# A change to a kernel

A Trainium2 kernel in raw Bass for eight cores. Each change is traced through the code before it is run; then its result is given, and at the end why.

## The inputs

From the reference program:

~~~python
D_MODEL = 1024
BATCH = 32
SEQ = 256
DEPTH = 1
DEC_BATCH = 8
DEC_SEQ = 1024
PAST_LEN = 256
GRID_W = 64
N_HEADS = 8
N_KV_HEADS = 2
HEAD_DIM = 64
GROUP = N_HEADS // N_KV_HEADS
ATTN_W = N_HEADS * HEAD_DIM
KV_W = N_KV_HEADS * HEAD_DIM
WINDOW = 128
ATTN_SCALE = HEAD_DIM ** -0.5
ROPE_BASE = 10000.0
ROPE_PAIRS_AXIS = HEAD_DIM // 4
D_RNN = 512
N_RNN_BLOCKS = 8
RNN_BLOCK = D_RNN // N_RNN_BLOCKS
CONV_W = 4
CONV_LEFT = 2
RG_C = 8.0
D_MIX = ATTN_W + D_RNN
D_IN = ATTN_W + 2 * KV_W + 2 * D_RNN
N_MOD = 6
PEER_HEADS = 8
N_KEYS = 128
N_EXPERTS = N_KEYS * N_KEYS
PEER_DQ = 256
PEER_TOPK = 16
PEER_BLOCK = 128
EPS = 1e-6
def setup_inputs(seed: int = 0) -> dict:
    key = jax.random.key(seed)
    ks = jax.random.split(key, 32)
    f32 = jnp.float32
    nrm = lambda k, shape, s: jax.random.normal(k, shape, f32) * s
    a0 = jax.random.uniform(ks[13], (DEPTH, 2, D_RNN), f32, 0.9, 0.999)
    sig = a0 ** (1.0 / RG_C)
    rg_lambda = jnp.log(sig) - jnp.log1p(-sig)
    return {
        "x_prompt": nrm(ks[0], (BATCH, SEQ, D_MODEL), 1.0),
        "x_sample": nrm(ks[1], (DEC_BATCH, DEC_SEQ, D_MODEL), 1.0),
        "cache_k": nrm(ks[2], (DEC_BATCH, DEPTH, PAST_LEN, N_KV_HEADS, HEAD_DIM), 1.0),
        "cache_v": nrm(ks[3], (DEC_BATCH, DEPTH, PAST_LEN, N_KV_HEADS, HEAD_DIM), 1.0),
        "state_rnn": nrm(ks[4], (DEC_BATCH, DEPTH, 2, D_RNN), 0.5),
        "c": nrm(ks[5], (DEC_BATCH, D_MODEL), 1.0),
        "c_ctx": nrm(ks[6], (D_MODEL,), 1.0),
        "w_mod": nrm(ks[7], (DEPTH, D_MODEL, N_MOD * D_MODEL), 0.5 * D_MODEL ** -0.5),
        "b_mod": nrm(ks[8], (DEPTH, N_MOD * D_MODEL), 0.02),
        "g_norm_mix": 1.0 + nrm(ks[9], (DEPTH, D_MODEL), 0.1),
        "g_norm_ffn": 1.0 + nrm(ks[10], (DEPTH, D_MODEL), 0.1),
        "w_in": nrm(ks[11], (DEPTH, D_MODEL, D_IN), D_MODEL ** -0.5),
        "conv_w": nrm(ks[12], (DEPTH, CONV_W, D_RNN), CONV_W ** -0.5),
        "conv_b": nrm(ks[14], (DEPTH, D_RNN), 0.02),
        "rg_w_a": nrm(ks[15], (DEPTH, 2, N_RNN_BLOCKS, RNN_BLOCK, RNN_BLOCK), RNN_BLOCK ** -0.5),
        "rg_b_a": nrm(ks[16], (DEPTH, 2, D_RNN), 0.02),
        "rg_w_i": nrm(ks[17], (DEPTH, 2, N_RNN_BLOCKS, RNN_BLOCK, RNN_BLOCK), RNN_BLOCK ** -0.5),
        "rg_b_i": nrm(ks[18], (DEPTH, 2, D_RNN), 0.02),
        "rg_lambda": rg_lambda,
        "attn_sink": nrm(ks[19], (DEPTH, N_HEADS), 0.5),
        "w_out": nrm(ks[20], (DEPTH, D_MIX, D_MODEL), D_MIX ** -0.5),
        "peer_w_query": nrm(ks[21], (DEPTH, D_MODEL, PEER_HEADS, PEER_DQ), D_MODEL ** -0.5),
        "peer_sub_keys": nrm(ks[22], (DEPTH, PEER_HEADS, 2, N_KEYS, PEER_DQ // 2), (PEER_DQ // 2) ** -0.5),
        "peer_u": nrm(ks[23], (DEPTH, N_EXPERTS, D_MODEL), D_MODEL ** -0.5),
        "peer_v": nrm(ks[24], (DEPTH, N_EXPERTS, D_MODEL), PEER_HEADS ** -0.5),
        "g_final": 1.0 + nrm(ks[25], (D_MODEL,), 0.1),
    }
~~~

## The kernel

This version passes the check below. Parts that the changes do not touch are left out, as marked.

~~~python
import numpy as np
from contextlib import ExitStack
import concourse.bass as bass
import concourse.mybir as mybir
from concourse.bass_utils import run_bass_kernel_spmd
F32 = mybir.dt.float32
BF16 = mybir.dt.bfloat16
I32 = mybir.dt.int32
U32 = mybir.dt.uint32
AF = mybir.ActivationFunctionType
ALU = mybir.AluOpType
AX = mybir.AxisListType
NCORES = 8
D = 1024
KC = 8
# ... lines 16 to 22 left out
NEXP = 16384
NG = 4
TPG = 4
TG = TPG * 128
NBLK = 128
GC = 8
NCH = NBLK // GC
LAG = 1
AT_NORM = lambda k: 2 + 6 * k
AT_QUERY = lambda c: 28 + 4 * c
# ... lines 33 to 39 stand in the diff
    def __init__(self, nc, es, at, final):
        self.nc, self.es, self.at, self.final = nc, es, at, final
        self.sem = {}
        self.count = {}
        self.passed = {}
    def _get(self, name):
        if name not in self.sem:
            self.sem[name] = self.es.enter_context(self.nc.semaphore("s_" + name))
            self.count[name] = 0
        return self.sem[name]
    def then_inc(self, inst, name, key=None, by=1):
        inst.then_inc(self._get(name), by)
        self.count[name] += by
        self.at[(name, key)] = self.count[name]
    def wait_ge(self, eng, name, key=None):
        value = self.at[(name, key)] if self.final else self.at.get((name, key), 1)
        if self.passed.get((eng.engine, name), 0) < value:
            eng.wait_ge(self._get(name), value)
            self.passed[(eng.engine, name)] = value
# ... lines 59 to 71 left out
def emit(at, final):
    nc = bass.Bass("TRN2", target_bir_lowering=False)
    def din(name, shape, dt=F32):
        return nc.dram_tensor(name, list(shape), dt, kind="ExternalInput").ap()
    def dout(name, shape, dt=F32):
        return nc.dram_tensor(name, list(shape), dt, kind="ExternalOutput").ap()
# ... lines 78 to 110 left out
    wq16_d = nc.dram_tensor("wq16_scr", [2048, D], BF16, kind="Internal").ap()
    gate_d = nc.dram_tensor("gate_scr", [NG, 16, 128, 128 * 32], BF16, kind="Internal").ap()
    mods_d = nc.dram_tensor("mods_scr", [2, 6144], F32, kind="Internal").ap()
    x1_d = nc.dram_tensor("x1_scr", [2048, D], F32, kind="Internal").ap()
    pe, act, dve, pool, sp = nc.tensor, nc.scalar, nc.vector, nc.gpsimd, nc.sync
    with ExitStack() as es:
        S = Sems(nc, es, at, final)
        def ps(stack, name, shape, dt=F32):
            return stack.enter_context(nc.psum_tensor("pp_" + name, list(shape), dt))
        def sb(stack, name, shape, dt=F32):
            return stack.enter_context(nc.sbuf_tensor("sb_" + name, list(shape), dt))
# ... lines 122 to 130 left out
        sinkT = sb(es, "sinkT", [128, 8])
        esink = sb(es, "esink", [128, 8])
        stT = sb(es, "stT", [128, 8])
        rgs = sb(es, "rgs", [128, 24])
        hb = sb(es, "hb", [128, 16])
        rgtmp = sb(es, "rgtmp", [128, 8])
        Gb = sb(es, "Gb", [128, D])
        SHb = sb(es, "SHb", [128, D])
        GAb = sb(es, "GAb", [128, D])
# ... lines 140 to 151 stand in the diff
            S.then_inc(sp.dma_start(out=fvec[:], in_=fv_d), "c_fvec", by=16)
            S.then_inc(sp.dma_start(out=sinkT[:], in_=sink_d), "c_sink", by=16)
            S.then_inc(sp.dma_start(out=stT[:], in_=stT_d), "c_st", by=16)
            S.then_inc(sp.dma_start(out=cT[:], in_=cT_d), "c_cT", by=16)
            S.then_inc(sp.dma_start(out=bmod2[:], in_=bmod_d.to_broadcast([2, 6144])), "c_bmod", by=16)
            wmod_v = wmod_d.rearrange("(kc p) n -> p kc n", p=128)
            def load_wm(nb):
                if nb >= 4:
                    S.wait_ge(sp, "mods_mm", nb - 4)
                for hf in range(2):
                    S.then_inc(sp.dma_start(out=wm[nb % 4][:, hf * 4:(hf + 1) * 4, :],
                                      in_=wmod_v[:, hf * 4:(hf + 1) * 4, nb * 512:(nb + 1) * 512]),
                         f"wm{nb % 4}", nb, by=16)
            for nb in range(3):
                load_wm(nb)
# ... lines 167 to 173 stand in the diff
                S.then_inc(sp.dma_start(out=mods_d[:, nb * 512:(nb + 1) * 512], in_=mrow[nb % 2][:]),
                     f"mods_out{nb % 2}", nb, by=16)
        def act_mods():
            S.wait_ge(act, "c_sink")
            S.then_inc(act.activation(out=esink[:], in_=sinkT[:], func=AF.Exp), "act_const", "esink")
            S.wait_ge(act, "c_fvec")
            S.then_inc(act.activation(out=rgtmp[:], in_=fvec[:, 36:44], func=AF.Exp, scale=-1.0), "act_const", "exp")
            S.wait_ge(act, "act_const", "exp")
            S.then_inc(act.activation(out=rgtmp[:], in_=rgtmp[:], func=AF.Ln, bias=1.0, scale=1.0), "act_const", "softplus")
            S.wait_ge(act, "c_cT")
            S.then_inc(act.activation(out=sgT[:], in_=cT[:], func=AF.Sigmoid), "act_const", "sgT")
        def dve_mods():
# ... lines 186 to 188 left out
            for nb in range(12):
                S.wait_ge(dve, "mods_mm", nb)
                if nb >= 2:
                    S.wait_ge(dve, f"mods_out{nb % 2}", nb - 2)
                S.then_inc(dve.tensor_tensor(out=mrow[nb % 2][:], in0=psP[nb % 2][0:2, :],
                                       in1=bmod2[:, nb * 512:(nb + 1) * 512], op=ALU.add), "mods_row", nb)
        def pe_mods():
            S.wait_ge(pe, "dve_const", "sT")
            for nb in range(12):
                S.wait_ge(pe, f"wm{nb % 4}", nb)
                if nb >= 2:
                    S.wait_ge(pe, "mods_row", nb - 2)
                for kc in range(KC):
                    mm = pe.matmul(psP[nb % 2][0:2, :], lhsT=sT[:, 2 * kc:2 * kc + 2], rhs=wm[nb % 4][:, kc, :],
                                   start=(kc == 0), stop=(kc == KC - 1))
                S.then_inc(mm, "mods_mm", nb)
        def mods_over(eng):
            S.wait_ge(eng, "mods_out0", 10)
            S.wait_ge(eng, "mods_out1", 11)
        def sp_load_mods(which, stage, ga=True, pro=True):
            base = 0 if stage == "A" else 3 * D
            gsrc = gmix_d if stage == "A" else gffn_d
            def row(off):
                return mods_d[which:which + 1, base + off:base + off + D].to_broadcast([128, D])
            if ga:
                S.then_inc(sp.dma_start(out=GAb[:], in_=row(2 * D)), "m_ga", (stage, which), by=16)
            if pro:
                S.then_inc(sp.dma_start(out=SHb[:], in_=row(0)), "m_sh", (stage, which), by=16)
                S.then_inc(sp.dma_start(out=Gb[:], in_=row(D)), "m_g", (stage, which), by=16)
                S.then_inc(sp.dma_start(out=gtmp[:], in_=gsrc.to_broadcast([128, D])), "m_gt", (stage, which), by=16)
# ... lines 219 to 224 left out
        hm = sb(esA, "hm", [128, KC, 1024], BF16)
# ... lines 226 to 231 left out
        PT = [sb(esA, f"PT{i}", [128, 5, 512], BF16) for i in range(2)]
        xr = sb(esA, "xr", [128, 4, 1036])
        gy = sb(esA, "gy", [128, 4, 1024], BF16)
# ... lines 235 to 243 left out
        w_in = sb(esA, "w_in", [128, KC, D_IN], BF16)
        w_out = sb(esA, "w_out", [128, KC, D], BF16)
        rgw = sb(esA, "rgw", [128, 16, 128])
        wsw = sb(esA, "wsw", [128, KC, 640], BF16)
# ... lines 248 to 259 left out
        xo = [v for buf in (qT, gy) for v in [buf[:].bitcast(F32).rearrange("p a b -> p (a b)")[:, i * D:(i + 1) * D] for i in range(2)]]
        xo += [buf[:, i, :] for buf in (rg_t, rg_g) for i in range(2)]
# ... lines 262 to 264 left out
        def pool_mixer():
            S.then_inc(pool.dma_start(out=identb[:], in_=ident_d), "c_identb", by=16)
            S.wait_ge(pool, "mods_mm", 8)
            win_v = win_d.rearrange("(kc p) n -> p kc n", p=128)
            for kc in range(KC):
                S.then_inc(pool.dma_start(out=w_in[:, kc, :], in_=win_v[:, kc, :]), "w_in", by=16)
            mods_over(pool)
# ... lines 272 to 274 left out
            wsw_v = wsw_d.rearrange("(kc p) n -> p kc n", p=128)
            for kc in range(0, KC, 4):
                S.then_inc(pool.dma_start(out=wsw[:, kc:kc + 4, :], in_=wsw_v[:, kc:kc + 4, :]), "wsw", by=16)
            wout_v = wout_d.rearrange("(kc p) n -> p kc n", p=128)
            for kc in range(KC):
                S.then_inc(pool.dma_start(out=w_out[:, kc, :], in_=wout_v[:, kc, :]), "w_out", by=16)
            S.then_inc(pool.dma_start(out=mask2[:], in_=mask_d.rearrange("p (a b) -> p a b", a=2)), "c_mask", by=16)
            S.then_inc(pool.dma_start(out=ckT[:], in_=ckT_d), "c_ckT", by=16)
            cv_v = cv_d.rearrange("(kt p) (k d) -> p kt k d", p=128, k=2)
            S.wait_ge(pool, "filled", "cvz")
            for kvh in range(2):
                S.then_inc(pool.dma_start(out=cvz[:, :, kvh, 0:64], in_=cv_v[:, :, kvh, :]), "c_cvz", by=16)
# ... lines 287 to 299 stand in the diff
            S.then_inc(pool.dma_start(out=uv16_d[rows, i % 2 * D:(i % 2 + 1) * D], in_=src[rows, :]), f"conv{i // 4}", by=16)
        def load_x(s, tl):
            r = s * 8 + tl
            if r >= NXT:
                S.wait_ge(sp, "xn", ((r - NXT) // 8, (r - NXT) % 8))
            src = xs_d if s else xp_d
# ... lines 306 to 312 stand in the diff
            S.then_inc(sp.dma_start(out=cosT[:], in_=cos_d), "c_cos", by=16)
            S.then_inc(sp.dma_start(out=sinT[:], in_=sin_d), "c_sin", by=16)
            sp_load_mods(0, "A", pro=False)
            for s in range(2):
                if s == 0:
                    for t in range(8):
                        S.wait_ge(sp, "kv", (0, t))
                        S.then_inc(sp.dma_start(out=nk_d[t * 128:(t + 1) * 128, :], in_=kvf[t % 4][:, 0:128]), f"o_kv{t % 4}", ("k", t), by=16)
                        S.then_inc(sp.dma_start(out=nv_d[t * 128:(t + 1) * 128, :], in_=kvf[t % 4][:, 128:256]), f"o_kv{t % 4}", ("v", t), by=16)
                    S.wait_ge(sp, "dve_mod", ("A", 0))
                    S.wait_ge(sp, "xn", (0, 7))
                    sp_load_mods(1, "A", ga=False)
# ... lines 325 to 341 left out
                if s == 0:
                    sp_load_mods(1, "A", pro=False)
# ... lines 344 to 346 left out
        def units(s):
            u = [("xr", nb, ch) for nb in range(2) for ch in range(4)]
            u += [("gy", nb, ch) for nb in range(2) for ch in range(4)]
            for nb in range(2):
                for p in range(5):
                    u += [("q", nb, p)] + ([("qs", nb, p)] if s else [])
# ... lines 353 to 358 left out
        def wait_unit(eng, s, unit):
            what, i, j = unit
            if what == "v":
                S.wait_ge(eng, "kv", (s, i))
            elif what in ("q", "qs"):
                S.wait_ge(eng, "qk", (s, unit))
            else:
                S.wait_ge(eng, what, (s, i, j))
        def main_items(s):
            return [u for u in units(s) if u[0] not in ("xr", "qs")] + [("att", it, 0) for it in range(16)]
        AT_RG = lambda ch: 4 + 9 * ch
        def slots_of(s, b):
            if s == 0:
                return [(i, b // 2 * 2 + i, False) for i in range(2)]
            return [(i, b - 1 + i, False) for i in (0, 2, 1) if 0 <= b - 1 + i < 8] + [(3, 0, True), (4, 1, True)]
# ... lines 374 to 380 stand in the diff
                pe_out(s)
        def pe_unit(s, x):
            what, i, j = units(s)[x]
            if x >= 2:
                wait_unit(pe, s, units(s)[x - 2])
            elif s == 1:
                S.wait_ge(pe, "o_mul", (0, 6, x))
            bank = psP[x % 2]
            if what == "v":
                c0 = 512 if s == 0 else 640
                for kc in range(KC):
                    mm = pe.matmul(bank[:, 0:768 - c0], lhsT=hm[:, kc, i * 128:(i + 1) * 128], rhs=w_in[:, kc, c0:768],
                                   start=(kc == 0), stop=(kc == KC - 1))
            else:
                w = wsw if what == "qs" else w_in
                c0 = {"xr": 768, "gy": 1280, "q": 0, "qs": 0}[what] + j * 128
                for kc in range(KC):
                    mm = pe.matmul(bank[:], lhsT=w[:, kc, c0:c0 + 128], rhs=hm[:, kc, i * 512:(i + 1) * 512],
                                   start=(kc == 0), stop=(kc == KC - 1))
            S.then_inc(mm, "pj", (s, x))
        def pe_scores(s, it):
            b, kvh = it // 2, it % 2
            rows = slice(kvh * 64, kvh * 64 + 64)
            for sl in slots_of(s, b):
                n = score_list(s).index((it, sl))
# ... lines 406 to 409 left out
                S.then_inc(pe.matmul(psS_A[n % 3][:], lhsT=keys[rows, kt * 128:(kt + 1) * 128], rhs=qT[rows, :, b * 128:(b + 1) * 128],
                                     start=True, stop=True), "sc", (s, n))
        def pe_values(s, it):
            b, kvh = it // 2, it % 2
            sls = slots_of(s, b)
            S.wait_ge(pe, "p_exp", (s, score_list(s).index((it, sls[-1]))))
            if s == 1:
                S.wait_ge(pe, "p_mask", it)
            if it >= 2:
                S.wait_ge(pe, "att_o", (s, it - 2))
            for p in range(4):
                for n, (place, kt, cached) in enumerate(sls):
                    vals = cvz if cached else vz
                    mm = pe.matmul(psP[it % 2][:, p * 65:(p + 1) * 65], lhsT=PT[it % 2][:, place, p * 128:(p + 1) * 128],
                                   rhs=vals[:, kt, kvh, :], start=(n == 0), stop=(n == len(sls) - 1))
            S.then_inc(mm, "pv", (s, it))
        def pe_turn(s, b):
# ... lines 427 to 429 left out
            elif s == 1:
# ... lines 431 to 434 left out
        def pe_front(s):
            def turn_in(tl):
                S.wait_ge(pe, "xn", (s, tl))
                if tl >= 2:
                    S.wait_ge(pe, "hm", (s, tl - 2))
                for kc in range(KC):
                    tp = pe.transpose(psSb[tl % 2][:, kc * 128:(kc + 1) * 128], xn[tl % 2][:, kc * 128:(kc + 1) * 128], identb[:])
# ... lines 442 to 445 left out
            S.wait_ge(pe, "hm", (s, 3))
# ... lines 447 to 449 left out
            S.wait_ge(pe, "hm", (s, 7))
# ... lines 451 to 482 left out
        def pe_rg(s):
            for ch in range(4):
                for k, (d, gate) in enumerate([(0, 0), (0, 1), (1, 0), (1, 1)]):
                    yield AT_RG(ch) + k - 1
                    S.wait_ge(pe, "xc", (s, ch))
                    for half in range(2):
                        if k > 0 or ch > 0:
                            S.wait_ge(pe, "rg_tanh", (s, ch, k - 1, half) if k > 0 else (s, ch - 1, 3, half))
                        elif s == 1:
# ... lines 492 to 496 left out
        def pe_out(s):
# ... lines 498 to 500 left out
            for tl in range(8):
                for half in range(2):
                    if tl >= 2:
                        S.wait_ge(pe, "o_mul", (s, tl - 2, half))
                    for mc in range(KC):
                        mix = hm[:, mc, tl * 128:(tl + 1) * 128] if mc < 4 else rnn16[:, mc - 4, tl * 128:(tl + 1) * 128]
                        mm = pe.matmul(out_bank(tl, half)[:], lhsT=mix, rhs=w_out[:, mc, half * 512:(half + 1) * 512],
                                       start=(mc == 0), stop=(mc == KC - 1))
                    S.then_inc(mm, "omm", (s, tl, half))
            if s == 0:
                S.wait_ge(pe, "c_ident")
                S.wait_ge(pe, "rnn", (3, 1))
                S.then_inc(pe.transpose(psT[0:32, 0:128], rnn_o[:].rearrange("p a b c -> p (a b c)"), ident[:]), "rnn_tp")
        def act_stats(xt, st, name, key):
            ss, rt, _ = st
            S.then_inc(act.activation(out=junk_act[:], in_=xt[:], func=AF.Square, accum_out=ss[:]), name + "_ss", key)
# ... lines 517 to 523 stand in the diff
            what, i, j = units(s)[x]
            bank = psP[x % 2]
            S.wait_ge(act, "pj", (s, x))
            cols = slice(i * 512, (i + 1) * 512)
            if what == "xr":
                S.wait_ge(act, *(("xr_pad",) if s else ("filled", "xr")))
                if s == 0:
                    dst, src = xr_seq[:, j, 2 * i:2 * i + 2, 2:258], bank[:].rearrange("p (s t) -> p s t", s=2)
                else:
                    dst, src = xr[:, j, 2 + i * 512:514 + i * 512], bank[:]
                S.then_inc(act.activation(out=dst, in_=src, func=AF.Copy), "xr", (s, i, j))
            elif what == "gy":
                if s == 1:
                    residual_over(act, 0, (2, 3))
                S.then_inc(act.activation(out=gy[:, j, cols], in_=bank[:], func=AF.Gelu_apprx_tanh), "gy", (s, i, j))
            elif what == "q":
                S.then_inc(act.activation(out=kT[:, cols] if j == 4 else qT[:, j, cols], in_=bank[:], func=AF.Copy), "qk", (s, ("q", i, j)))
            elif what == "v":
# ... lines 542 to 547 left out
                S.then_inc(act.activation(out=vz[:, i, :, 0:64], in_=v.rearrange("p (k d) -> p k d", k=2), func=AF.Copy), "kv", (s, i))
        def act_front(s):
            def stats(tl):
                r = s * 8 + tl
                S.wait_ge(act, f"xt{r % NXT}", r)
                if tl >= 2:
                    S.wait_ge(act, "st_rs", (s, tl - 2))
                act_stats(xt[r % NXT], st[tl % 2], "st", (s, tl))
            def hm_copy(tl):
                S.wait_ge(act, "tp", (s, tl))
                S.then_inc(act.activation(out=hm[:, :, tl * 128:(tl + 1) * 128],
# ... lines 559 to 567 stand in the diff
                act_unit(s, x)
                hm_copy(4 + x)
            for x in range(4, 8):
                act_unit(s, x)
            if s == 1:
                S.wait_ge(act, "rnn_tp")
                S.then_inc(act.activation(out=rnn_t[:], in_=psT[0:32, 0:128], func=AF.Copy), "rnn_t")
            rg = Side(act_rg(s))
            for t, item in enumerate(main_items(s)):
                what, i, j = item
                if what == "att":
                    for sl in slots_of(s, i // 2):
                        n = score_list(s).index((i, sl))
                        S.wait_ge(act, "sc", (s, n))
                        if i >= 2:
                            S.wait_ge(act, "pv", (s, i - 2))
# ... lines 584 to 587 left out
                elif not (s == 1 and what == "q"):
# ... lines 589 to 592 left out
        def act_turned(s, b):
            S.wait_ge(act, "ot_tp", (s, b))
            S.then_inc(act.activation(out=hm[:, 0:4, b * 128:(b + 1) * 128],
                                      in_=psTb[:, 0:512].rearrange("p (c t) -> p c t", c=4), func=AF.Copy), "att_h", (s, b))
        def act_rg(s):
            S.wait_ge(act, "dve_const", "hb")
            for ch in range(4):
                for k, (d, gate) in enumerate([(0, 0), (0, 1), (1, 0), (1, 1)]):
# ... lines 601 to 605 left out
                    elif s == 1:
# ... lines 607 to 612 left out
                                                  bias=hb[:, gate * 8 + fi:gate * 8 + fi + 1]), "rg_tanh", (s, ch, k, half))
                    if gate == 1:
                        S.wait_ge(act, "rg_tanh", (s, ch, k - 1, 1))
                        S.then_inc(act.activation(out=rg_t[:, d, :], in_=rg_a[:, d, :], func=AF.Exp, scale=rgs[:, 8 + fi:9 + fi],
                                                  bias=rgs[:, 16 + fi:17 + fi]), "rg_exp", (s, ch, d, 0))
                        S.wait_ge(act, "rg_exp", (s, ch, d, 0))
                        S.then_inc(act.activation(out=rg_a[:, d, :], in_=rg_a[:, d, :], func=AF.Exp, scale=rgs[:, fi:fi + 1],
                                                  bias=rgs[:, fi:fi + 1]), "rg_exp", (s, ch, d, 1))
                yield AT_RG(ch) + 5
# ... lines 622 to 628 stand in the diff
            S.then_inc(dve.tensor_scalar(out=rgs[:, 16:24], in0=rgtmp[:], scalar1=-8.0, scalar2=LN_QUARTER, op0=ALU.mult, op1=ALU.add),
                       "dve_const", "rgsq")
            S.wait_ge(dve, "c_fvec")
            S.then_inc(dve.tensor_scalar(out=hb[:], in0=fvec[:, 20:36], scalar1=0.5, scalar2=None, op0=ALU.mult), "dve_const", "hb")
            for s in range(2):
                dve_front(s)
                dve_out(s)
        def dve_front(s):
            if s == 1:
# ... lines 638 to 640 left out
            dve_load_mods(s, "A")
            S.wait_ge(dve, "m_sh", ("A", s))
            S.wait_ge(dve, "dve_mod", ("A", s))
            for tl in range(8):
# ... lines 645 to 650 left out
                S.then_inc(dve.scalar_tensor_tensor(out=x[:], in0=x[:], scalar=rstd[:, 0:1], in1=Gb[:], op0=ALU.mult, op1=ALU.mult),
                           "xn", ("gain", s, tl))
                S.wait_ge(dve, "xn", ("gain", s, tl))
                if tl >= 2:
                    S.wait_ge(dve, "tp", (s, tl - 2))
                elif s == 1:
                    S.wait_ge(dve, "tp", (0, 6 + tl))
                S.then_inc(dve.tensor_tensor(out=xn[tl % 2][:], in0=x[:], in1=SHb[:], op=ALU.add), "xn", (s, tl))
            if s == 1:
# ... lines 660 to 665 stand in the diff
                what, i, j = item
                if what == "att":
                    if i == 0:
                        dve_mask(s, 0)
                    if i < 15:
                        dve_mask(s, i + 1)
                    dve_att(s, i)
                elif s == 1 and what == "q":
                    x = units(s).index(item)
# ... lines 675 to 678 left out
                    else:
                        S.wait_ge(dve, "pv", (0, 15))
                        residual_over(dve, 0, (0, 1))
                    S.wait_ge(dve, "pj", (s, x))
                    S.then_inc(dve.tensor_tensor(out=rt1[:], in0=psP[x % 2][:], in1=cosT[:, cols], op=ALU.mult), "qk", (s, ("q", i, j)))
                    S.wait_ge(dve, "pj", (s, x + 1))
                    S.then_inc(dve.tensor_tensor(out=rt2[:], in0=psP[(x + 1) % 2][:], in1=sinT[:, cols], op=ALU.mult), "qk", (s, ("qs", i, j)))
                    S.wait_ge(dve, "qk", (s, ("qs", i, j)))
# ... lines 687 to 689 left out
        def dve_mask(s, it):
            if s == 0:
                return
            edge = [sl for sl in slots_of(s, it // 2) if sl[0] in (0, 2)]
            for sl in edge:
                S.wait_ge(dve, "p_exp", (s, score_list(s).index((it, sl))))
                pt = PT[it % 2][:, sl[0], :].rearrange("p (h q) -> p h q", h=4)
                m = dve.tensor_tensor(out=pt, in0=pt, in1=mask2[:, sl[0] // 2, :].unsqueeze(1).to_broadcast([128, 4, 128]), op=ALU.mult)
            S.then_inc(m, "p_mask", it)
        def dve_att(s, it):
            b, kvh = it // 2, it % 2
            S.wait_ge(dve, "act_const", "esink")
            S.wait_ge(dve, "pv", (s, it))
            o = psP[it % 2][:, 0:260].rearrange("p (h x) -> p h x", h=4)
            if it > 0 or s > 0:
                S.wait_ge(dve, "att_o", (s, it - 1) if it > 0 else (0, 15))
            S.then_inc(dve.tensor_tensor(out=den[:], in0=o[:, :, 64], in1=esink[:, kvh * 4:kvh * 4 + 4], op=ALU.add), "den", ("sum", s, it))
            S.wait_ge(dve, "den", ("sum", s, it))
            S.then_inc(dve.reciprocal(out=den[:], in_=den[:]), "den", ("rec", s, it))
            S.wait_ge(dve, "den", ("rec", s, it))
            if b >= 2:
                S.wait_ge(dve, "ot_tp", (s, b - 2))
            elif s == 1:
                S.wait_ge(dve, "ot_tp", (0, 6 + b))
            S.then_inc(dve.tensor_tensor(out=ob[b % 2][:, kvh * 256:(kvh + 1) * 256].rearrange("p (h x) -> p h x", h=4), in0=o[:, :, 0:64],
                                         in1=den[:].unsqueeze(2).to_broadcast([128, 4, 64]), op=ALU.mult), "att_o", (s, it))
        def dve_rg(s):
            S.wait_ge(dve, "c_st")
            for ch in range(4):
# ... lines 719 to 723 left out
                elif s == 1:
# ... lines 725 to 766 left out
                S.wait_ge(dve, "gy", (s, 1, 3))
                if s == 1:
                    S.wait_ge(dve, "omm", (0, 7, 1))
                S.then_inc(dve.tensor_tensor(out=rnn16[:, ch, 0:1024], in0=rg_g[:, 0, :], in1=gy[:, ch, :], op=ALU.mult), "rg_out", (s, ch))
        def dve_out(s):
            S.wait_ge(dve, "m_ga", ("A", s))
# ... lines 773 to 792 left out
        h2T = [sb(esB, f"h2T{i}", [128, KC, TG], BF16) for i in range(2)]
        U = [sb(esB, f"U{i}", [128, KC, 128], BF16) for i in range(4)]
        V = [sb(esB, f"V{i}", [128, GC, 512], BF16) for i in range(3)]
        Wc = [sb(esB, f"Wc{i}", [128, 16, GC, 32], BF16) for i in range(2)]
        gl = [sb(esB, f"gl{i}", [128, 2, TG], BF16) for i in range(2)]
        P = [sb(esB, f"P{i}", [128, GC, TG], BF16) for i in range(2)]
# ... lines 799 to 802 left out
        wq = [sb(esB, f"wq{i}", [128, KC, 128], BF16) for i in range(2)]
# ... lines 804 to 829 left out
        Wst = [sb(esB, f"Wst{i}", [128, 128, 32], BF16) for i in range(2)]
# ... lines 831 to 834 left out
        psR = ps(es, "psR", [128, 512])
        psS = ps(es, "psS", [128, 512])
        psRb = psR[:].bitcast(BF16)
# ... lines 838 to 850 left out
        def passes(block, route, final):
            first = [Side(r) for r in route(0)]
            for h in range(2 * NBLK):
                for r in first:
                    r.run(h)
            for r in first:
                r.run(1 << 30)
            ahead = []
            behind = None
            for n in range(N_ALL + GC):
                g, blk = n // NBLK, n % NBLK
                if blk == 0:
                    for r in ahead:
                        r.run(1 << 30)
                    ahead = [Side(r) for r in route(g + 1)] if g + 1 < NG else []
                    behind = Side(final(g - 1)) if g > 0 else None
                for half in range(2):
                    block(n, half)
                    if behind:
                        behind.run(2 * blk + half)
                    for r in ahead:
                        r.run(2 * blk + half)
            if behind:
                behind.run(1 << 30)
        def x1_tile(g, k):
            return x1t[:] if g else acc[:, k, :]
        def sp_experts():
            mixer_over(sp)
            S.then_inc(sp.dma_start(out=GFb[:], in_=gfin_d.to_broadcast([128, D])), "c_gfb", by=16)
            sp_load_mods(0, "B")
            def load_u(n):
                if n >= 4:
                    S.wait_ge(sp, "umm", n - 4)
                b = n % NBLK
                S.wait_ge(sp, f"conv{b // 16}")
                S.then_inc(sp.dma_start(out=U[n % 4][:], in_=uv16_d[b * 128:(b + 1) * 128, 0:D].rearrange("p (k e) -> p k e", k=KC)),
# ... lines 887 to 892 stand in the diff
                r = (ch % NCH) * GC * 128
                S.wait_ge(sp, f"conv{ch % NCH // 2}")
                S.then_inc(sp.dma_start(out=V[i][:], in_=uv16_d[r:r + GC * 128, D + half * 512:D + (half + 1) * 512]
                                        .rearrange("(b j) d -> j b d", j=128)), f"V{i}", (ch, half), by=16)
            def load_w(ch):
                g = ch // NCH
                if ch >= 2:
                    S.wait_ge(sp, "pm", (ch - 2) * GC + GC - 1)
                for i in range(2):
                    S.wait_ge(sp, f"o_W{i}", (g, 14 + i))
# ... lines 903 to 912 stand in the diff
            for n in range(NG * NBLK):
                if n + 3 < NG * NBLK:
                    load_u(n + 3)
                ch = n // GC
                if n % GC == 1:
                    load_v(ch, 0)
                if n % GC == 5:
                    load_v(ch, 1)
                if n % GC == (6 if (ch + 1) % NCH == 0 else 2) and ch + 1 < NG * NCH:
# ... lines 922 to 931 stand in the diff
            yield 0
            if g == 2:
                S.wait_ge(pool, "h2b", (1, TPG - 1))
                S.wait_ge(pool, "dve_mod", ("B", 0))
                row = mods_d[1:2, 3 * D:6 * D]
                S.then_inc(pool.dma_start(out=SHb[:], in_=row[:, 0:D].to_broadcast([128, D])), "m_sh2", by=16)
                S.then_inc(pool.dma_start(out=Gb[:], in_=row[:, D:2 * D].to_broadcast([128, D])), "m_g2", by=16)
            for k in range(TPG):
                yield max(0, AT_NORM(k) - 3)
                t = g * TPG + k
                if g > 0 and k > 0:
                    S.wait_ge(pool, "h2b", (g, k - 1))
                elif g > 0:
                    S.wait_ge(pool, "h2b", (g - 1, TPG - 1))
                S.then_inc(pool.dma_start(out=x1_tile(g, k), in_=x1_d[t * 128:(t + 1) * 128, :]), f"x1t{k}", g, by=16)
            if g == 0:
# ... lines 948 to 962 stand in the diff
                t = g * TPG + k
                if t > 0:
                    S.wait_ge(pool, "yt", ("add", (t - 1) // TPG, (t - 1) % TPG))
                S.then_inc(pool.dma_start(out=xf[:], in_=x1_d[t * 128:(t + 1) * 128, :]), "xf", (g, k), by=16)
                yield AT_FINAL(k) + 3
                S.wait_ge(pool, "yt", (g, k))
                dst = ys_d[(t - NTP) * 128:(t - NTP + 1) * 128, :] if t >= NTP else yp_d[t * 128:(t + 1) * 128, :]
                S.then_inc(pool.dma_start(out=dst, in_=yt[:]), "o_y", (g, k), by=16)
                if g == 1 and k == TPG - 1:
                    S.wait_ge(pool, "yt", ("ga", g, k))
# ... lines 973 to 979 stand in the diff
                t = g * TPG + k
                S.wait_ge(pe, "c_identb")
                S.wait_ge(pe, "h2b", (g, k))
                if k > 0:
                    S.wait_ge(pe, "h2T", (g, k - 1))
                elif g > 0:
                    S.wait_ge(pe, "ijgT", (g - 1, TPG - 1))
                for kc in range(KC):
                    tp = pe.transpose(psRb[:, kc * 128:(kc + 1) * 128], h2b[t % 2][:, kc * 128:(kc + 1) * 128], identb[:])
# ... lines 989 to 1000 stand in the diff
                query(c)
                yield AT_QUERY(c) + 3
                S.wait_ge(pe, "qc", (g, c))
                if c > 0:
                    S.wait_ge(pe, "scs", (g, c - 1))
                elif g > 0:
                    S.wait_ge(pe, "scs", (g - 1, 15))
                for k in range(TPG):
                    mm = pe.matmul(psS[:, k * 128:(k + 1) * 128], lhsT=qc[c % 2][:, k * 128:(k + 1) * 128], rhs=skT[:, c, :],
                                   start=True, stop=True)
                S.then_inc(mm, "smm", (g, c))
        def pe_hot(g):
            for k in range(TPG):
                yield AT_HOT(k, 0)
# ... lines 1015 to 1019 left out
                for i in range(3):
                    tp = pe.transpose(psR[:, i * 128:(i + 1) * 128], ijg[k % 2][:, i, :], ident[:])
                S.then_inc(tp, "ijgtp", (g, k))
                for b in range(32):
                    yield AT_HOT(k, b // 2) + 3
                    w = (g * TPG + k) * 32 + b
                    S.wait_ge(pe, "hot", (g, k, b // 2))
                    if w >= 2:
                        S.wait_ge(pe, "wev", ((w - 2) // 128, (w - 2) // 32 % TPG, (w - 2) % 32))
                    for tt in range(4):
                        mm = pe.matmul(psW[w % 2][:, tt * 128:(tt + 1) * 128], lhsT=hotB[w // 2 % 2][:, w % 2, :, tt],
                                       rhs=hotA[w // 2 % 2][:, w % 2, :, tt], start=True, stop=True)
                    S.then_inc(mm, "wmm", (g, k, b))
# ... lines 1033 to 1037 left out
        def pe_first(n):
# ... lines 1039 to 1042 left out
            S.wait_ge(pe, "h2T", (g, TPG - 1))
            if n >= 2:
                S.wait_ge(pe, "gelu", n - 2)
            for kc in range(KC):
                mm = pe.matmul(psU[n % 2][:], lhsT=U[n % 4][:, kc, :], rhs=h2T[g % 2][:, kc, :],
                               start=(kc == 0), stop=(kc == KC - 1))
            S.then_inc(mm, "umm", n)
        def pe_second(n):
# ... lines 1051 to 1055 left out
            S.wait_ge(pe, f"V{(2 * ch + cols) % 3}", (ch, cols))
            if piece(n - 2):
                S.wait_ge(pe, "vev", n - 2)
            for b in range(GC):
                mm = pe.matmul(psV[n % 2][:], lhsT=P[ch % 2][:, b, k * 128:(k + 1) * 128], rhs=V[(2 * ch + cols) % 3][:, b, :],
                               start=(b == 0), stop=(b == GC - 1))
            S.then_inc(mm, "vmm", n)
        def pe_experts():
            mixer_over(pe)
            passes(pe_block, lambda g: [pe_route(g), pe_hot(g)], lambda g: iter(()))
        def act_route(g):
            for k in range(TPG):
# ... lines 1068 to 1076 left out
                S.then_inc(act.activation(out=h2T[g % 2][:, :, k * 128:(k + 1) * 128],
                                          in_=psRb.rearrange("p (k t) -> p k t", k=KC), func=AF.Copy), "h2T", (g, k))
            for c in range(16):
                yield AT_QUERY(c) + 1
                S.wait_ge(act, "qmm", (g, c))
                if c >= 2:
                    S.wait_ge(act, "smm", (g, c - 2))
                elif g > 0:
                    S.wait_ge(act, "smm", (g - 1, 14 + c))
                S.then_inc(act.activation(out=qc[c % 2][:], in_=psR[:], func=AF.Copy), "qc", (g, c))
# ... lines 1087 to 1090 left out
                elif g > 0:
# ... lines 1092 to 1117 left out
        def act_hot(g, k):
            yield AT_HOT(k, 0)
            S.wait_ge(act, "ijgtp", (g, k))
            if g * TPG + k > 0:
                S.wait_ge(act, "hot", (g, k - 1, 15) if k > 0 else (g - 1, TPG - 1, 15))
            S.then_inc(act.activation(out=ijgT[:], in_=psR[:, 0:384].rearrange("p (i t) -> p i t", i=3), func=AF.Copy),
                       "ijgT", (g, k))
            for b in range(32):
                yield AT_HOT(k, b // 2) + 3
                w = (g * TPG + k) * 32 + b
                S.wait_ge(act, "wmm", (g, k, b))
                q = w // 8
                if q >= 2:
                    S.wait_ge(act, f"o_W{q % 2}", ((q - 2) // 16, (q - 2) % 16))
# ... lines 1132 to 1137 stand in the diff
                if n >= 4:
                    S.wait_ge(act, "pm", n // 2 * 2 - 3)
                S.then_inc(act.activation(out=gl[n // 2 % 2][:, n % 2, :], in_=psU[n % 2][:], func=AF.Gelu_apprx_tanh), "gelu", n)
        def act_final(g):
            for k in range(TPG):
                yield AT_FINAL(k) + 1
                S.wait_ge(act, "yt", ("add", g, k))
                if g * TPG + k > 0:
                    S.wait_ge(act, "sF_rs", (g, k - 1) if k > 0 else (g - 1, TPG - 1))
                act_stats(yt, stF, "sF", (g, k))
        def act_experts():
            mixer_over(act)
            passes(act_block, lambda g: [act_route(g), act_hots(g)], act_final)
# ... lines 1151 to 1206 left out
        def dve_top(g, k):
# ... lines 1208 to 1211 left out
            elif g > 0:
# ... lines 1213 to 1298 left out
        def dve_hot(g, k):
            for b in range(16):
                yield AT_HOT(k, b) + 1
# ... lines 1302 to 1313 left out
        def dve_block(n, half):
            if half == 0 and n < NG * NBLK and n % 2 == 1:
# ... lines 1316 to 1320 left out
                S.then_inc(dve.tensor_tensor(out=P[ch % 2][:, b - 1:b + 1, :].rearrange("p b (s t) -> p b s t", s=16),
# ... lines 1322 to 1324 left out
            if half == 1 and piece(n):
# ... lines 1326 to 1328 left out
                if ch % NCH == 0:
                    if ch > 0:
                        S.wait_ge(dve, "yt", ("ga", ch // NCH - 1, k))
# ... lines 1332 to 1335 left out
        def dve_final(g):
            for k in range(TPG):
# ... lines 1338 to 1346 left out
                S.then_inc(dve.tensor_tensor(out=yt[:], in0=acc[:, k, :], in1=GAb[:], op=ALU.mult), "yt", ("ga", g, k))
                S.wait_ge(dve, "yt", ("ga", g, k))
# ... lines 1349 to 1356 left out
        def dve_experts():
            mixer_over(dve)
            passes(dve_block, lambda g: [dve_route(g), dve_hots(g)], dve_final)
# ... lines 1360 to 1385 left out
def _consts():
# ... lines 1387 to 1399 left out
    U = (ki <= qi).astype(np.float32)
# ... lines 1401 to 1417 left out
    for ch in range(4):
# ... lines 1419 to 1472 left out
~~~

## The check

Each version is built for the chip and then run in the instruction-level simulator with its race detector on. The run must end, and the outputs must be finite and agree with the reference within bounds. A version can fail by a data race, a semaphore race, a deadlock, NaN or inf, wrong values, a read of memory that it has not written, or a refusal by the build. The simulator fills memory that was never written with NaN and refuses most reads of bytes that still belong to an earlier tile. The race detector takes semaphore waits and drains, with what follows from them, as order. Queue order serves between TensorE's matmuls and transposes, except in the row-tile case below; on another engine it does not order a compute instruction's write after an earlier compute instruction's read, whatever the distance. It also counts as data races, when nothing orders them, two engines on one PSUM bank and 32-partition quadrant, reads included; two matmuls from different row tiles of one tiling mode into one bank and quadrant; and two Pool instructions in which different Q7 cores both read or both write the same 16 partitions, the cores being counted from each operand's start partition. A wait on an engine's compute instruction covers its earlier compute instructions. Most reads of SBUF or PSUM bytes last written under another tensor's name are refused, padding included.

## Change 1, to the kernel above

~~~diff
--- before.py
+++ after.py
@@ -33,7 +33,9 @@
 AT_TOP = lambda k, step: (97, 114, 150, 186)[k] + (step if k == 0 else 2 * step)
 AT_HOT = lambda k, b: (115, 151, 187, 223)[k] + (b * 36 // 16 if k < 3 else b * 19 // 16)
 AT_FINAL = lambda k: 7 + 4 * k
-LATE_CONV = 8
+ROUTE_CONV = 12
+PASS_CONV = 4
+AT_CONV = lambda i: 30 + 40 * i
 NXT = 3
 LN_QUARTER = -2 * 0.6931471805599453
 class Sems:
@@ -140,12 +142,12 @@
         gtmp = sb(es, "gtmp", [128, D])
         junk_act = sb(es, "junk_act", [128, D], BF16)
         es0 = ExitStack()
+        wm = [sb(es0, f"wm{i}", [128, KC, 512]) for i in range(4)]
+        bmod2 = sb(es0, "bmod2", [2, 6144])
+        mrow = [sb(es0, f"rows{i}", [2, 512]) for i in range(2)]
         cT = sb(es0, "cT", [128, 16])
         sgT = sb(es0, "sgT", [128, 16])
         sT = sb(es0, "sT", [128, 16])
-        bmod2 = sb(es0, "bmod2", [2, 6144])
-        wm = [sb(es0, f"wm{i}", [128, KC, 512]) for i in range(4)]
-        mrow = [sb(es0, f"rows{i}", [2, 512]) for i in range(2)]
         es0.close()
         def sp_mods():
             S.then_inc(sp.dma_start(out=ident[:], in_=ident_d), "c_ident", by=16)
@@ -167,7 +169,10 @@
             for nb in range(12):
                 if nb + 3 < 12:
                     load_wm(nb + 3)
-                if nb == 9:
+                if nb == 6:
+                    S.wait_ge(sp, "mods_out0", 2)
+                    S.wait_ge(sp, "mods_out1", 3)
+                    sp_load_mods(0, "A", ga=False)
                     for tl in range(NXT):
                         load_x(0, tl)
                 S.wait_ge(sp, "mods_row", nb)
@@ -287,13 +292,13 @@
             for i in range(2):
                 S.then_inc(pool.dma_start(out=wq16_d[i * 1024:(i + 1) * 1024, :], in_=wq_d[i * 1024:(i + 1) * 1024, :]),
                            "wq_conv", by=16)
-            for i in range(32 - LATE_CONV):
+            for i in range(32 - ROUTE_CONV - PASS_CONV):
                 S.wait_ge(pool, *CONV_AT[i])
                 convert(i)
         CONV_AT = []
         for s in range(2):
-            CONV_AT += [("hm", (s, 7)), ("gy", (s, 1, 0)), ("qk", (s, ("q", 0, 1))), ("qk", (s, ("q", 0, 4))), ("qk", (s, ("q", 1, 3))),
-                        ("kv", (s, 3))] + [("pv", (s, it)) for it in (0, 2, 5, 8, 11, 14)]
+            CONV_AT += [("gy", (s, 1, 0)), ("qk", (s, ("q", 0, 1))), ("qk", (s, ("q", 0, 4))), ("qk", (s, ("q", 1, 3))), ("kv", (s, 3))]
+            CONV_AT += [("pv", (s, it)) for it in (0, 3, 6)]
         def convert(i):
             rows = slice(i // 2 * 1024, (i // 2 + 1) * 1024)
             src = (pu_d, pv_d)[i % 2]
@@ -306,7 +311,6 @@
             S.then_inc(sp.dma_start(out=xt[r % NXT][:], in_=src[tl * 128:(tl + 1) * 128, :]), f"xt{r % NXT}", r, by=16)
         def sp_mixer():
             mods_over(sp)
-            sp_load_mods(0, "A", ga=False)
             S.then_inc(sp.dma_start(out=rgw[:], in_=rgw_d.rearrange("p (a b) -> p a b", a=16)), "c_rgw", by=16)
             for tl in range(NXT, 8):
                 load_x(0, tl)
@@ -374,7 +378,7 @@
         def score_list(s):
             return [(it, sl) for it in range(16) for sl in slots_of(s, it // 2)]
         def pe_mixer():
-            mods_over(pe)
+            S.wait_ge(pe, "mods_row", 11)
             S.wait_ge(pe, "c_identb")
             for s in range(2):
                 pe_front(s)
@@ -517,7 +521,6 @@
             S.wait_ge(act, name + "_ss", key)
             S.then_inc(act.activation(out=rt[:], in_=ss[:], func=AF.Sqrt, scale=1.0 / D, bias=EPS), name + "_rt", key)
         def act_mixer():
-            mods_over(act)
             for s in range(2):
                 act_front(s)
         def act_unit(s, x):
@@ -559,9 +562,11 @@
                                           in_=psSb[tl % 2].rearrange("p (k t) -> p k t", k=KC), func=AF.Copy), "hm", (s, tl))
             stats(0)
             stats(1)
+            S.wait_ge(act, "mods_mm", 11)
             for tl in range(4):
                 stats(tl + 2)
                 hm_copy(tl)
+            mods_over(act)
             for x in range(4):
                 if x < 2:
                     stats(x + 6)
@@ -622,7 +627,6 @@
                 S.wait_ge(act, "rg_b", ("min", s, ch))
                 S.then_inc(act.activation(out=rg_t[:], in_=rg_t[:], func=AF.Sqrt, scale=-1.0, bias=0.25), "rg_sqrt", (s, ch))
         def dve_mixer():
-            mods_over(dve)
             S.wait_ge(dve, "act_const", "softplus")
             S.then_inc(dve.tensor_scalar(out=rgs[:, 0:8], in0=rgtmp[:], scalar1=-4.0, scalar2=None, op0=ALU.mult), "dve_const", "rgs4")
             S.then_inc(dve.tensor_scalar(out=rgs[:, 8:16], in0=rgtmp[:], scalar1=-8.0, scalar2=None, op0=ALU.mult), "dve_const", "rgs8")
@@ -660,6 +664,7 @@
                 S.wait_ge(dve, "c_cos")
                 S.wait_ge(dve, "c_sin")
                 S.wait_ge(dve, "c_mask")
+            mods_over(dve)
             rg = Side(dve_rg(s))
             rg.run(-1)
             for t, item in enumerate(main_items(s)):
@@ -887,6 +892,8 @@
                            f"U{n % 4}", n, by=16)
             def load_v(ch, half):
                 i = (2 * ch + half) % 3
+                if 2 * ch + half < 3:
+                    S.wait_ge(sp, "qmm", (0, 15))
                 if 2 * ch + half >= 3:
                     p = 2 * ch + half - 3
                     S.wait_ge(sp, "vmm", last_piece(p // 2, p % 2))
@@ -903,10 +910,11 @@
                 S.then_inc(sp.dma_start(out=Wc[ch % 2][:].rearrange("p s i t -> p s (i t)"),
                                         in_=gate_d[g, :, :, (ch % NCH) * 256:(ch % NCH) * 256 + 256].rearrange("s j x -> j s x")),
                            f"Wc{ch % 2}", ch, by=16)
+            for i in range(4):
+                S.then_inc(sp.dma_start(out=wq0_buf(i), in_=wq16_d[i * 512:(i + 1) * 512, :].rearrange("(j p) x -> p j x", p=128)),
+                           "wq0all", i, by=16)
             wq_at = {AT_QUERY(c) // 2 - 3: c for c in range(16)}
             S.wait_ge(sp, "wq_conv")
-            for c in range(16):
-                load_wq(0, c)
             for n in range(3):
                 load_u(n)
             load_w(0)
@@ -922,10 +930,16 @@
                     load_w(ch + 1)
                 if n // NBLK + 1 < NG and n % NBLK in wq_at:
                     load_wq(n // NBLK + 1, wq_at[n % NBLK])
+        def wq0_buf(i):
+            buf = V[i] if i < 3 else P[0]
+            return buf[:].rearrange("p b d -> p (b d)").rearrange("p (j x) -> p j x", j=4)
+        def wq_tile(g, c, kc):
+            return wq[c % 2][:, kc, :] if g else wq0_buf(c // 4)[:, c % 4, kc * 128:(kc + 1) * 128]
         def load_wq(g, c):
-            if g * 16 + c >= 2:
-                p = g * 16 + c - 2
-                S.wait_ge(sp, "qmm", (p // 16, p % 16))
+            if c >= 2:
+                S.wait_ge(sp, "qmm", (g, c - 2))
+            elif g > 1:
+                S.wait_ge(sp, "qmm", (g - 1, 14 + c))
             S.then_inc(sp.dma_start(out=wq[c % 2][:], in_=wq16_d[c * 128:(c + 1) * 128, :].rearrange("p (k e) -> p k e", k=KC)),
                        f"wq{c % 2}", (g, c), by=16)
         def pool_route(g):
@@ -948,15 +962,13 @@
                 S.then_inc(pool.dma_start(out=skT[:], in_=skT_d.rearrange("p (a b) -> p a b", a=16)), "c_skT", by=16)
                 S.then_inc(pool.dma_start(out=iota16[:], in_=iota_d.rearrange("p (j x) -> p j x", j=16)), "c_iota", by=16)
                 S.then_inc(pool.dma_start(out=iota128[:], in_=iotab_d.rearrange("p (i t) -> p i t", t=4)), "c_iotab", by=16)
-                for i in range(32 - LATE_CONV, 32):
+                S.wait_ge(pool, "wq0all", 3)
+                for i in range(32 - ROUTE_CONV - PASS_CONV, 32 - PASS_CONV):
                     convert(i)
-        def pool_hot(g):
-            for w in range(16):
-                k, q = w // 4, w % 4
-                yield AT_HOT(k, q * 4 + 3) + 5
-                S.wait_ge(pool, "wev", (g, k, q * 8 + 7))
-                S.then_inc(pool.dma_start(out=gate_d[g, w, :, :], in_=Wst[w % 2][:].rearrange("p i t -> p (i t)")),
-                           f"o_W{w % 2}", (g, w), by=16)
+            if g == 1:
+                for i in range(PASS_CONV):
+                    yield AT_CONV(i)
+                    convert(32 - PASS_CONV + i)
         def pool_final(g):
             for k in range(TPG):
                 yield max(0, AT_FINAL(k) - 8)
@@ -973,7 +985,7 @@
                     S.then_inc(pool.dma_start(out=GAb[:], in_=mods_d[1:2, 5 * D:6 * D].to_broadcast([128, D])), "m_ga2", by=16)
         def pool_experts():
             mixer_over(pool)
-            passes(lambda n, half: None, lambda g: [pool_route(g), pool_hot(g)], pool_final)
+            passes(lambda n, half: None, lambda g: [pool_route(g)], pool_final)
         def pe_route(g):
             for k in range(TPG):
                 yield AT_NORM(k) + 7
@@ -989,12 +1001,12 @@
                 S.then_inc(tp, "h2tp", (g, k))
             S.wait_ge(pe, "c_skT")
             def query(c):
-                S.wait_ge(pe, f"wq{c % 2}", (g, c))
+                S.wait_ge(pe, *((f"wq{c % 2}", (g, c)) if g else ("wq0all", 3)))
                 S.wait_ge(pe, "h2T", (g, TPG - 1))
                 if c > 0:
                     S.wait_ge(pe, "qc", (g, c - 1))
                 for kc in range(KC):
-                    mm = pe.matmul(psR[:], lhsT=wq[c % 2][:, kc, :], rhs=h2T[g % 2][:, kc, :], start=(kc == 0), stop=(kc == KC - 1))
+                    mm = pe.matmul(psR[:], lhsT=wq_tile(g, c, kc), rhs=h2T[g % 2][:, kc, :], start=(kc == 0), stop=(kc == KC - 1))
                 S.then_inc(mm, "qmm", (g, c))
             for c in range(16):
                 yield AT_QUERY(c)
@@ -1132,6 +1144,11 @@
                 t0 = (b % 8) * 4
                 S.then_inc(act.activation(out=Wst[q % 2][:, :, t0:t0 + 4], in_=psW[w % 2][:].rearrange("p (t i) -> p i t", t=4),
                                           func=AF.Copy), "wev", (g, k, b))
+                if b % 8 == 7:
+                    w = k * 4 + b // 8
+                    S.wait_ge(act, "wev", (g, k, b))
+                    S.then_inc(act.dma_start(out=gate_d[g, w, :, :], in_=Wst[w % 2][:].rearrange("p i t -> p (i t)")),
+                               f"o_W{w % 2}", (g, w), by=16)
         def act_block(n, half):
             if half == 0 and n < NG * NBLK:
                 S.wait_ge(act, "umm", n)
~~~

### Trace

1. The hunks, in order.
 - Constants: `ROUTE_CONV`, `PASS_CONV` and `AT_CONV` replace `LATE_CONV`.
 - `es0` layout: `wm` moves first, `cT`, `sgT`, `sT` last.
 - `sp_mods`: at `nb == 6` it waits on `mods_out0`/`mods_out1` and loads `SHb`, `Gb`, `gtmp` and the first `xt` tiles.
 - `pool_mixer` and `CONV_AT`: a new count of early conversions.
 - `sp_mixer`: its prologue load of mods is removed.
 - `pe_mixer`, `act_mixer`, `act_front`, `dve_mixer`: `mods_over` is replaced or moved later.
 - `load_v`: the first three loads wait on `qmm` (0,15).
 - `sp_experts`: four DMAs `wq0all` from `wq16_d` into `V[0..2]` and `P[0]`; the sixteen `load_wq(0, c)` go.
 - `wq0_buf`, `wq_tile`, `load_wq`: new addressing and waits.
 - `pool_route`: waits on `wq0all`, and the last four conversions move to g == 1. `pool_hot` is removed.
 - `query`: takes its weights through `wq_tile`.
 - `act_hot`: the `gate_d` stores, semaphores `o_W0`/`o_W1`, move to the ACT queue.

2. Early mods load. Are columns 0..2047 of row 0 in `mods_d` complete at nb = 6? `mods_out0` key 2 has value 32, and the nb = 4 store also increments that semaphore. Could the nb = 4 store help meet 32 too soon? SP issues it only after `mods_row` 4, and DVE reaches `mods_row` 4 only past `S.wait_ge(dve, f"mods_out{nb % 2}", nb - 2)`, that is, `mods_out0` key 2. So 32 was reached first; `mods_out1` key 3 goes the same way through `mods_row` 5. `SHb` takes columns 0..1023 (nb 0, 1) and `Gb` takes 1024..2047 (nb 2, 3). Later stores touch other columns. `GAb` still loads after `mods_over(sp)`.

3. The `es0` reorder. One `wm` tile is 8*512*4 = 16384 bytes, and `hm` is 8*1024*2 = 16384. ACT writes `hm` after `mods_mm` 11, which is past every PE read of `wm`. Placed first, `wm` takes the bytes under `hm`, provided nothing sizable stands before `hm` in the left-out lines. ACT's writes of `xr`, `gy` and `kT` follow `mods_over(act)`. DVE's front writes `xt` and `xn`, whose addresses are in left-out lines. The printed tiles up to `wsw` sum to 114880 bytes, against 94400 for `es0`, so tiles declared after `wsw` lie clear of it. Where `xt` and `xn` are declared is not shown, and this stays open.

4. PE without `mods_over`. PE's first writes to `psP` must follow DVE's reads of `psP` in `mods_row`. `S.wait_ge(pe, "mods_row", 11)` covers all twelve. PE reads neither `mrow` nor `mods_d`.

5. Conversion counts. 32-12-4 = 16, and `CONV_AT` has 2*(5+3) = 16 entries, so `CONV_AT[15]` exists. Route 0 does 16..27, route 1 does 28..31, making 32. `conv7` receives 28..31, and its final value of 64 is what `load_u` waits for at b ≥ 112.
 Can SP starve there? `load_u(112)` comes at n = 109 of group 0. Pool's route(1) runs alongside pass 0 and its blocking waits before the conversions are `h2b` (0,3) and (1,0..2), which DVE produces around blocks 1 to 10. These need only early U tiles under `conv0`. No cycle.

6. The `gate_d` stores on ACT. At b = 7 of k = 0, w = 0 and q = 0; in general q = 16g + w, so `Wst[w % 2]` is the tile just filled. `S.wait_ge(act, "wev", (g, k, b))` stands before the DMA, so the source is complete. Refilling waits on `o_W{q % 2}` for q-2, which also keeps one store per semaphore in flight. `load_w` still finds keys (g, 14) and (g, 15). ACT may issue DMAs through HWDGE and no cast is made. Reusing `w` is harmless, since it is set anew each trip.

7. Shapes of the new weight buffers. `V[i]` is [128,8,512], flattened to 4096 and split into [128,4,1024]; `P[0]` is [128,8,512], the same. The source rows i*512..i*512+511 as "(j p) x -> p j x" give [128,4,1024]. Query c reads buffer c//4, place c%4, columns kc*128, which are rows c*128.. of `wq16_d`. For c = 15 that is `P[0]` place 3, rows 1920..2047. Operands are bf16 and legal.

8. Reuse of `V` and `P[0]`. `load_v` for indices 0, 1, 2 waits on `qmm` (0,15). DVE's writes to `P[0]` come in pass 0, after its own route 0, which uses scores that follow `smm` (0,15), so after `qmm` (0,15); the exact wait is in left-out lines. `load_wq(1, 0)` and (1, 1) need no wait, since `wq` has no reader in group 0, and later ones wait on `qmm` (1, c-2).

9. Who orders the reads of `wq16_d`? The writers are Pool's two DMAs in `pool_mixer`, `out=wq16_d[i * 1024:(i + 1) * 1024, :]`, each adding 16 to `wq_conv`. SP's new loop is:
 `for i in range(4): S.then_inc(sp.dma_start(out=wq0_buf(i), in_=wq16_d[...]`
 and below it stand `wq_at = ...` and only then `S.wait_ge(sp, "wq_conv")`. In the version before, every read of `wq16_d` came after that wait. Here all four reads, covering rows 0..2047, are issued before it.

10. Could some earlier event give the same order? Pool itself never waits on `wq_conv` in the printed lines; it issues the two DMAs and goes on to `convert`. The Trainium skill's DMA page states that DMAs are not ordered by engine or queue and that the completion semaphore is the ordering an author has. In the printed lines SP waits for no `conv` completion before these reads, and mixer results produced by other engines prove nothing about `wq_conv`. SP's preceding gate is `mixer_over(sp)`, whose body is left out; the kernel's separate `wq_conv` wait after it suggests it does not include that semaphore. `S.wait_ge(pool, "wq0all", 3)` orders Pool after SP's reads, the opposite direction. The late wait still precedes `load_u` but protects no group 0 read.

11. Effect of that. In time the conversion probably lands long before stage B, as the mixer lies between, so the values are likely right. With no semaphore path between the Pool DMA's write and the SP DMA's read of the same DRAM bytes, the detector sees an unordered pair on every schedule.

12. Weighing. The read of `wq16_d` before `wq_conv` is certain from the printed lines unless `mixer_over` covers it. The open point on `xt`/`xn` addresses is weaker, and would be a data race too. No cycle, illegal operand or shape fault was found. The forecast is a data race in DRAM between Pool's `wq_conv` writes and SP's `wq0all` reads.

Verdict before the run: it fails with a data race (chance of passing: 9 in 100).

### Result

The version failed with a data race.

~~~text
RaceCondition: Single-core race (core 0)
READ(wq16_scr) without proper synchronization with prior op WRITE(wq16_scr) that updates s_wq_conv to 16, but this READ only waited on s_wq_conv >= 0. Both are SDMA packets (numbered per (queue, engine) ring, over the whole run, in the order their producers registered them): prior is packets on SWDGE queue 0 (qPoolDynamic) engines 0,1,2,3,4,5,6,7,8,9,10,11,12,13,14,15 (#23 on engine 0); current is packets on HWDGE queue of SP (qSPDynamicHW) engines 0,1,2,3,4,5,6,7,8,9,10,11,12,13,14,15 (#123 on engine 0): different DMA queues, and nothing but a waited semaphore orders packets across queues. Re [cut]
Prior Instruction I-1790 :  PL DMACopy out=[dt.bfloat16@wq16_scr_set:[[16384, 64], [1, 16384]]] in=[dt.float32@w_qt_set:[[16384, 64], [1, 16384]]] queue=qPoolDynamic mode=Copy oob_is_err=True cce_op=AluOpType.bypass single_packet=False ant_dge_precooked=False  update:S[s_wq_conv]+=16
Current Instruction I-244 :  SP DMACopy out=[dt.bfloat16@sb_V0_set:[[4096, 128], [1024, 4], [1, 1024]]] in=[dt.bfloat16@wq16_scr_set:[[1024, 128], [131072, 4], [1, 1024]]] queue=qSPDynamicHW mode=Copy oob_is_err=True cce_op=AluOpType.bypass single_packet=False ant_dge_precooked=True  update:S[s_wq0all]+=16
~~~

## Trying a fix

Steps 9 and 10 found this. The prior write, I-1790, is Pool's conversion into `wq16_d`, which raises `s_wq_conv` to 16. The current read, I-244, is SP's `wq0all` DMA into `V[0]`, which waited only for 0. The message is cut after "Re". A repair has to put SP's existing wait, whose final value is 32, ahead of all four reads.

~~~diff
--- before.py
+++ after.py
@@ -911,9 +911,9 @@
                                         in_=gate_d[g, :, :, (ch % NCH) * 256:(ch % NCH) * 256 + 256].rearrange("s j x -> j s x")),
                            f"Wc{ch % 2}", ch, by=16)
+            S.wait_ge(sp, "wq_conv")
             for i in range(4):
                 S.then_inc(sp.dma_start(out=wq0_buf(i), in_=wq16_d[i * 512:(i + 1) * 512, :].rearrange("(j p) x -> p j x", p=128)),
                            "wq0all", i, by=16)
             wq_at = {AT_QUERY(c) // 2 - 3: c for c in range(16)}
-            S.wait_ge(sp, "wq_conv")
             for n in range(3):
                 load_u(n)
~~~

The wait for `wq_conv` at 32 covers both Pool DMAs, so every read of `wq16_d` follows both writes; the later `load_wq` reads stay behind it on SP. Pool issues both conversions in `pool_mixer`, before its wait on `wq0all`, so no cycle arises. No count or space changes. The remaining risk is a fault hidden so far: the addresses of `xt` and `xn` against `es0`, which rest on left-out lines. Chance of passing: 77 in 100.

The patched version passed the check.

The pass confirms that the missing order before the four `wq0all` loads was the fault reported, and no second one showed; the patched version was not run on a chip. The patch cures it: SP issues each load only after both conversions have landed. It gives up only issuing these loads ahead of that wait, and keeps the rest of the change. The doubt over `xt` and `xn` rested on left-out lines, as the forecast said.

## Why change 1 failed

The rule is that a wait for the full completion count of a DMA's semaphore, or an order that follows from such a wait, puts a later DMA's read after that DMA's write, and queue order alone does not, on one queue or across queues; it rests on the Trainium skill's DMA page. In the first kernel the sixteen `load_wq(0, c)` calls came after `S.wait_ge(sp, "wq_conv")`, which protected every read of `wq16_d`.

On a chip nothing printed guarantees this order, so stale weights are possible. The conversion is issued in the mixer and likely lands well before stage B, so actual harm is unclear (not run).

The trace in hindsight. The forecast before the run was right. Steps 9 and 10 decided it.

Step 10 inferred that the left-out `mixer_over(sp)` does not cover `wq_conv`; the message's ">= 0" settles that. Step 3's open doubt over the addresses of `xt` and `xn`, and step 8's over the wait before DVE writes `P[0]`, rested on left-out lines. The patched version keeps both and the check reports nothing there. Step 11's guess that the values are likely right was not tested on the failing version.

One detail of step 5 is false: `h2b` (0,3) is not produced around blocks 1 to 10, since `passes` runs route 0 to its end before block 0. The step's conclusion stands.

To carry over. When a change replaces loads of a DRAM scratch tensor with new ones, check that a wait on its writer's completion semaphore, or another wait or drain from which that completion follows, comes before the new loads, either on the engine that issues them or on another engine whose later signal the issuing engine waits for, since queue order alone does not replace it.
